# A change to a kernel

A Trainium2 kernel in Tile. Each change is traced through the code before it is run; then its result is given, and at the end why.

## The inputs

From the reference program:

~~~python
D_MODEL = 1024
BATCH = 1
SEQ = 512
DEPTH = 2
HEAD_DIM = 128
N_MEM_TOK = 256
MEM_HEADS = 4
MEM_W = MEM_HEADS * HEAD_DIM
A_GROUPS = ((128, 1), (512, 4), (2048, 16))
N_A_GROUPS = len(A_GROUPS)
A_HEADS = 8
A_W = A_HEADS * HEAD_DIM
B_Q_HEADS = 8
B_KV_HEADS = 2
B_GROUP = B_Q_HEADS // B_KV_HEADS
B_W = B_Q_HEADS * HEAD_DIM
B_KV_W = B_KV_HEADS * HEAD_DIM
MIX_W = A_W
BRANCH_W = MIX_W + MEM_W
IN_A = 3 * N_A_GROUPS * A_W + MEM_W + BRANCH_W
IN_B = B_W + 2 * B_KV_W + MEM_W + BRANCH_W
ROPE_THETA = 500000.0
ROT_DIM_A = HEAD_DIM // 4
AXIAL_THETA = 10000.0
GRID_W = 64
Q_BLOCK = 128
EPS = 1e-6
N_A = (DEPTH + 1) // 2
N_B = DEPTH // 2
kernel_name = 'hybrid_dilated_axial_gqa_encoder'
_drawn_inputs = setup_inputs
def setup_inputs(seed: int = 0) -> dict:
    key = jax.random.key(seed)
    ks = jax.random.split(key, 16)
    nrm = jax.random.normal
    f32 = jnp.float32
    return {
        'x': nrm(ks[0], (BATCH, SEQ, D_MODEL), f32),
        'mem': nrm(ks[1], (BATCH, N_MEM_TOK, D_MODEL), f32),
        'norm_g': 1.0 + 0.01 * nrm(ks[2], (DEPTH, D_MODEL), f32),
        'mem_norm_g': 1.0 + 0.01 * nrm(ks[3], (DEPTH, D_MODEL), f32),
        'w_mem_kv': nrm(ks[4], (DEPTH, D_MODEL, 2 * MEM_W), f32) * D_MODEL ** -0.5,
        'mem_qn_g': 1.0 + 0.01 * nrm(ks[5], (DEPTH, HEAD_DIM), f32),
        'mem_kn_g': 1.0 + 0.01 * nrm(ks[6], (DEPTH, HEAD_DIM), f32),
        'w_out': nrm(ks[7], (DEPTH, BRANCH_W, D_MODEL), f32) * BRANCH_W ** -0.5,
        'w_in_a': nrm(ks[8], (N_A, D_MODEL, IN_A), f32) * D_MODEL ** -0.5,
        'qn_a': 1.0 + 0.01 * nrm(ks[9], (N_A, N_A_GROUPS, HEAD_DIM), f32),
        'kn_a': 1.0 + 0.01 * nrm(ks[10], (N_A, N_A_GROUPS, HEAD_DIM), f32),
        'w_in_b': nrm(ks[11], (N_B, D_MODEL, IN_B), f32) * D_MODEL ** -0.5,
        'qn_b': 1.0 + 0.01 * nrm(ks[12], (N_B, HEAD_DIM), f32),
        'kn_b': 1.0 + 0.01 * nrm(ks[13], (N_B, HEAD_DIM), f32),
    }
def setup_inputs(seed=0):
    import zlib
    import numpy as np
    out = dict(_drawn_inputs(seed))
    spreads = {}
    factors = {'norm_g': 8.0,
     'mem_norm_g': 8.0,
     'mem_qn_g': 8.0,
     'mem_kn_g': 8.0,
     'qn_a': 8.0,
     'kn_a': 8.0,
     'qn_b': 8.0,
     'kn_b': 8.0}
    for name, (base, spread) in spreads.items():
        noise = np.random.default_rng([zlib.crc32(name.encode()), seed]).standard_normal(out[name].shape)
        drawn = base * np.exp(spread * noise) if base else spread * noise
        out[name] = __import__('jax').numpy.asarray(drawn.astype(out[name].dtype))
    for name, factor in factors.items():
        out[name] = (out[name] * factor).astype(out[name].dtype)
    return out
~~~

## The kernel

This version passes the check below. Parts that the changes do not touch are left out, as marked.

~~~python
import math
from contextlib import ExitStack
import numpy as np
import concourse.bass as bass
import concourse.tile as tile
from concourse import mybir
from concourse._compat import with_exitstack
F32 = mybir.dt.float32
F32R = mybir.dt.float32r
AF = mybir.ActivationFunctionType
ALU = mybir.AluOpType
AX = mybir.AxisListType
PSUM = bass.MemoryType.PSUM
DRAM = bass.MemoryType.DRAM
D, S, NM = 1024, 512, 256
# ... lines 16 to 18 left out
NBIG, NM4, NS2, SCRATCH = 7, 23, 14, 2048
RING, LEAD = 4, 2
BULK, ACTIVE, SET_AT, WARM, MEM_B, PREP_Y, ACC_AT, PREP_B, HALF, SET_B = 2, 2, 15, 1, 12, 1, 4, 1, {"a": 3, "b": 3, "o": 0}, 1
MEM_STEP = 1, 1
MEM_D = 4
PD = 2
EO = 2, 2, 1, 2, 2, 1
# ... lines 26 to 35 stand in the diff
        self.urgent = []
        self.bulk = []
        self.after = []
        self.first = []
        self.banks = []
    def release(self, gen, delay):
        self.banks.append([self.slot + delay, gen])
    def free(self):
        due = [t for t in self.banks if t[0] <= self.slot + 1]
        self.banks = [t for t in self.banks if t[0] > self.slot + 1]
        for _, gen in due:
            try:
                self.urgent.append([self.slot + 1 + max(1, next(gen)), gen])
            except StopIteration:
                pass
    def spawn(self, gen, delay=0):
        self.urgent.append([self.slot + delay, gen])
    def later(self, gen, delay=0):
        self.bulk.append([self.slot + delay, gen])
    def late(self, f):
        self.after.append(f)
    def soon(self, f):
        self.first.append(f)
# ... lines 59 to 67 left out
    def tick(self, bulk=None):
        self.slot += 1
        self._begin()
        for t in list(self.urgent):
            if t[0] <= self.slot:
                self._step(self.urgent, t)
        n = bulk or BULK
        for t in self.bulk[:ACTIVE]:
            if n and t[0] <= self.slot:
                self._step(self.bulk, t)
                n -= 1
        for f in self.after:
            f()
        self.after = []
    def half(self):
# ... lines 83 to 88 left out
        self.after = []
# ... lines 90 to 94 left out
def trunk_kernel(ctx: ExitStack, tc: tile.TileContext, x, mem, wall, norm_g, mem_norm_g, gcol,
                 qn_a, kn_a, qn_b, kn_b, ident_d, mask_d, tab_a, tab_b, out):
    nc = tc.nc
    V, A, G, T = nc.vector, nc.scalar, nc.gpsimd, nc.tensor
    pool = ctx.enter_context(tc.tile_pool(name="pool", bufs=1))
    small = ctx.enter_context(tc.tile_pool(name="small", bufs=8))
    psum = ctx.enter_context(tc.tile_pool(name="psum", bufs=4, space=PSUM))
    dram = ctx.enter_context(tc.tile_pool(name="dram", bufs=4, space=DRAM))
    ctx.enter_context(tc.manual_schedule())
    drv = Driver()
    def big(dt=F32, name="big"):
        return pool.tile([128, 2048], dt, tag="big", name=name, bufs=NBIG)
    def m4(dt=F32, name="m4"):
        return pool.tile([128, 1024], dt, tag="m4", name=name, bufs=NM4)
    def s2(dt=F32, name="s2"):
        return pool.tile([128, 512], dt, tag="s2", name=name, bufs=NS2)
    def pj(name="pj"):
        return psum.tile([128, 512], F32, tag="pj", name=name, bufs=4)
    def at(name="at"):
        return psum.tile([128, 512], F32, tag="at", name=name, bufs=4)
    def sm(n, name):
        return small.tile([128, n], F32, tag="sm%d" % n, name=name)
    def split(hi, lo, src, act=True):
        if act:
            A.copy(hi, src)
        else:
            V.tensor_copy(hi, src)
        V.tensor_tensor(lo, src, hi.bitcast(F32), ALU.subtract)
    def mm3(o, lh, ll, rh, rl, start, stop):
        T.matmul(o, lh, rh, start=start, stop=False, skip_group_check=True)
        T.matmul(o, lh, rl, start=False, stop=False, skip_group_check=True)
        T.matmul(o, ll, rh, start=False, stop=stop, skip_group_check=True)
    def mm_early(o, a, b, c, d, start):
        T.matmul(o, a, b, start=start, stop=False, skip_group_check=True)
        T.matmul(o, c, d, start=False, stop=False, skip_group_check=True)
    def mm_late(o, a, b, stop):
# ... lines 131 to 139 stand in the diff
            self.users = {}
            g = 0
            for c in SEQ:
                kind, d = PLAN[c], sum(pieces(k) for k in PLAN[:c])
                base = len(self.items)
                if kind in GROUPS:
                    units, nb = GROUPS[kind]
                    for u in range(units):
                        for x in (2 * u, 2 * u + 1):
                            self.items.append((c, "P", x))
                            self.last.append(g + (u + 1) * nb - 1)
                            self.allocs.append(((c, "P", x), d, kind))
                            self.users[c, "P", x] = 1
                            d += 1
# ... lines 154 to 169 stand in the diff
            assert sum(pieces(k) for k in PLAN) == wall.shape[0]
            self.g = -1
            self.live = 0
            self.tile, self.load_at, self.at, self.lo_at = {}, {}, {}, {}
            self.n_hi = self.n_lo = self.taken = 0
            self.op, self.hi_at = [], []
        def use(self, key):
            if key[1] == "T4":
                key = (key[0], "21", key[2])
            self.users[key] -= 1
            if not self.users[key]:
                self.live -= 1
        def dma(self, most=9):
            while self.allocs and self.live < KEEP[self.allocs[0][2]] and most:
                most -= 1
                key, d, _ = self.allocs.pop(0)
                self.live += 1
                self.tile[key] = m4(name="wl")
                self.load_at[key] = self.g
                if key[1][0] != "T":
                    self.at[key] = self.g
                nc.sync.dma_start(self.tile[key], wall[d])
        def ripe(self, at, key, force, n=None):
            return key in at and (force or self.g - at[key] >= (LEAD if n is None else n))
        def sum(self, force=False, want=None):
            for n, (key, d) in enumerate(self.sums[:8]):
                if want and key != want:
                    continue
                c, k, x = key
                if k == "T1" and c >= T1_DMA:
                    if not self.ripe(self.load_at, key, force):
                        continue
                    G.dma_start(self.tile[key], wall[d], accum_op=ALU.add)
                elif k == "T1":
                    if not (self.ripe(self.load_at, key, force) and self.ripe(self.at, (c, "11", x), force)):
                        continue
                    V.tensor_tensor(self.tile[key], self.tile[key], self.tile[c, "11", x], ALU.add)
                    self.use((c, "11", x))
                elif k == "T2":
                    if not (self.ripe(self.load_at, key, force) and self.ripe(self.at, (c, "T1", x), force, 1 if c < T1_DMA else None)):
                        continue
                    G.dma_start(self.tile[key], self.tile[c, "T1", x], accum_op=ALU.add)
                    self.use((c, "T1", x))
                elif k == "T3":
                    if not self.ripe(self.load_at, key, force):
                        continue
                    G.dma_start(self.tile[key], wall[d], accum_op=ALU.add)
                else:
                    if not (self.ripe(self.lo_at, (c, "21", x), force, 1) and self.ripe(self.at, (c, "T2", x), force)):
                        continue
                    self.tile[key] = self.tile[c, "21", x]
                    G.dma_start(self.tile[key], self.tile[c, "T2", x], accum_op=ALU.add)
                    self.use((c, "T2", x))
                self.at[key] = self.g
                self.sums.pop(n)
                return True
            return False
        def hi(self, force=False):
            i = self.n_hi
            if i >= len(self.items) or not self.ripe(self.at, self.items[i], force, 1 if self.items[i][1] == "T1" and self.items[i][0] < T1_DMA else None):
                return False
            if i >= RING and self.last[i - RING] > self.g - (not force and self.items[i - RING][1] != "P"):
# ... lines 232 to 234 left out
            wo = pool.tile([128, 1024], F32R, tag="wo", name="wo", bufs=RING)
            A.copy(wh, self.tile[self.items[i]])
            self.hi_at.append(self.g)
            self.op.append((wh, wo))
            return True
        def lo(self):
            i = self.n_lo
            self.n_lo += 1
            wh, wo = self.op[i]
            key = self.items[i]
            V.tensor_tensor(wo, self.tile[key], wh.bitcast(F32), ALU.subtract)
            self.lo_at[key] = self.g
            self.use(key)
        def ready(self, n):
            while self.n_lo < n:
                if self.n_hi == self.n_lo:
                    key = self.items[self.n_hi]
                    if key not in self.at:
                        self.dma()
                    while key not in self.at:
                        assert self.sum(True, key) or self.sum(True), (self.g, key)
# ... lines 256 to 273 left out
    def chunk(units, nb, group, evac, pre=None):
        ps = [None] * nb
        for u in range(units):
            w = []
            for h, l in (W.take(), W.take()):
                w += [(h[:, k * 512:(k + 1) * 512], l[:, k * 512:(k + 1) * 512]) for k in range(2)]
            for b in range(nb):
                if u == 0:
                    ps[b] = pj()
                if pre:
                    pre(u, b)
                group(w, u, b, ps[b])
                drv.free()
                if u == units - 1:
                    drv.release(evac(b, ps[b]), 2)
                W.advance()
# ... lines 290 to 302 stand in the diff
                yield from ev("22", u, snap["s5", u])
        def diff(u):
            if (u, "22") not in snap:
                c = snap[u, "22"] = snap["s5", u]
                V.tensor_tensor(c, c, snap["s3", u], ALU.subtract)
        def add(q, name, u, b):
# ... lines 309 to 349 stand in the diff
                        drv.release(f(*arg, u, bank[s][u]), d)
                drv.tick()
    def rstd_of(ss, n):
        r = sm(n, "rstd")
        e = sm(n, "mse")
        G.tensor_scalar(e, ss, EPS, None, ALU.add)
        G.tensor_tensor(r, e, half[:, 0:n], ALU.pow)
# ... lines 357 to 363 left out
    half = pool.tile([128, 8], F32, name="half")
    ones = tabs[0:1, 0:128]
    V.memset(half, -0.5)
    V.memset(ones, 1.0)
    A.activation(small.tile([128, 1], F32, tag="sm1", name="warm"), half[:, 0:1], AF.Exp)
    class Act:
        def __init__(self, n):
            per = 1024 // n
            self.tiles = [[m4(F32R, "act").rearrange("p (k t) -> p k t", k=per) for _ in range(8 // per)] for _ in range(2)]
            self.part = [[t[:, k] for t in ts for k in range(per)] for ts in self.tiles]
            self.per = per
        def block(self, part, j, cs):
            return self.tiles[part][4 * j // self.per][:, 4 * j % self.per:4 * j % self.per + 4, cs]
    def norm_1(xb, both=False):
        ss = sm(2, "ss")
        for j in range(2):
            jk = s2(name="sq")
            if both and j:
                V.tensor_tensor_reduce(jk, xb[j], xb[j], 1.0 / 1024.0, 0.0, ALU.mult, ALU.add, ss[:, j:j + 1])
            else:
                A.activation(jk, xb[j], AF.Square, scale=1.0 / 32.0, accum_out=ss[:, j:j + 1])
        r, e = sm(1, "rstd"), sm(1, "mse")
        G.tensor_tensor(e, ss[:, 0:1], ss[:, 1:2], ALU.add)
        return rstd_of(e, 1)
    def norm_2(xb, r, row, js=(0, 1)):
        for j in js:
            V.scalar_tensor_tensor(xb[j], xb[j], r, row[j], ALU.mult, ALU.mult)
    def turn4(src, hi, lo, mid=None):
# ... lines 392 to 400 left out
    def norm_3(xb, dst, c0, j):
        cs = slice(c0, c0 + 128)
# ... lines 403 to 406 left out
    def proj_t(act, sels, evac, pre=None):
        def group(w, u, b, p):
            for k in range(4):
                kk = 4 * u + k
                mm_early(p, sels[b](act, 0, kk), w[k][0], sels[b](act, 1, kk), w[k][0], kk == 0)
            for k in range(4):
                kk = 4 * u + k
                mm_late(p, sels[b](act, 0, kk), w[k][1], kk == 7)
        chunk(2, len(sels), group, evac, pre)
    part = {}
# ... lines 417 to 420 left out
    def slot(H, k, c):
# ... lines 422 to 425 left out
        cs = slice(c * 128, (c + 1) * 128)
        return part[k][:, 0, :, cs], part[k][:, 1, :, cs]
    def first_t(H, top, c):
        ps = [(k, turn4(top[j], *slot(H, k, c))) for k, j in (("12", 1), ("11", 0))]
        for k, p in ps:
            A.copy(whole(k, c), p)
    def diffs_t(H, low, c):
        f22 = whole("22", c)
        A.copy(f22, turn4(low[1], None, None))
        p = turn4(low[0], None, None)
        yield 1
        s1, s3 = whole("S1", c), whole("S3", c)
        V.tensor_tensor(s1, p, f22, ALU.subtract)
        V.tensor_tensor(s3, full["11", c], p, ALU.subtract)
        split(*slot(H, "S1", c), s1)
    def rest_t(H, c, ds):
        def put(k, f):
            hi, lo = slot(H, k, c)
            A.copy(hi, f)
            drv.late(lambda: V.tensor_tensor(lo, f, hi.bitcast(F32), ALU.subtract))
        s1, s2_, s4, s3, f22 = [full.pop((k, c)) for k in ("S1", "11", "12", "S3", "22")]
        V.tensor_tensor(s2_, s1, s2_, ALU.subtract)
        V.tensor_tensor(s4, s4, s2_, ALU.add)
        put("S2", s2_)
        yield ds[0]
        put("S4", s4)
        yield ds[1]
        put("S3", s3)
        yield ds[2]
        put("22", f22)
        yield 1
# ... lines 457 to 474 left out
    def halves(t):
        return [t[:, 0:512], t[:, 512:1024]]
# ... lines 477 to 479 left out
        rows[name] = halves(t)
# ... lines 481 to 510 left out
    def mem_kv(layer, M, pre=None):
        kt_ = [m4(F32R, "kmT").rearrange("p (h t) -> p h t", h=4) for _ in range(2)]
        vt_ = [m4(F32R, "vm").rearrange("p (b e) -> p b e", b=2) for _ in range(2)]
        def ev_k(b, p):
            r = head_sq(p)
            def rest():
# ... lines 517 to 519 left out
                cs = slice(b * 128, (b + 1) * 128)
# ... lines 521 to 542 left out
    def mem_attn(qm, km, vm, put, step):
        sc, pr, pts, tp, oo = {}, {}, {}, {}, {}
        def score(i):
            h, b2 = divmod(i, 2)
            sp = sc[i] = at("sm").rearrange("p (b k) -> p b k", b=2)
            for j in range(2):
                cs = slice((2 * b2 + j) * 128, (2 * b2 + j + 1) * 128)
# ... lines 550 to 560 left out
        def scale(i):
            _, _, rd, pp = pr[i]
            for j in range(2):
                A.activation(pp[:, j], pp[:, j], AF.Copy, scale=rd[:, j:j + 1])
        def turn(i):
            pp = pr.pop(i)[3]
            pt2 = m4(F32R, "pmT").rearrange("p (a k q) -> p a k q", a=2, k=2)
            pts[i] = [pt2[:, 0], pt2[:, 1]]
            pt = tp[i] = at("pmt").rearrange("p (k q) -> p k q", k=2)
# ... lines 570 to 572 left out
        def hi(i):
            A.copy(pts[i][0], tp[i])
        def lo(i):
            V.tensor_tensor(pts[i][1], tp.pop(i), pts[i][0].bitcast(F32), ALU.subtract)
        def pv(i):
            h, b2 = divmod(i, 2)
            p = pts.pop(i)
            if b2 == 0:
                oo[h] = at("om")
            o, hs = oo[h][:, b2 * 256:b2 * 256 + 256], slice(h * 128, (h + 1) * 128)
            for k in range(2):
                mm_early(o, vm[0][:, k, hs], p[0][:, k], vm[1][:, k, hs], p[0][:, k], k == 0)
            for k in range(2):
                mm_late(o, vm[0][:, k, hs], p[1][:, k], k == 1)
        def out_(i):
            h, b2 = divmod(i, 2)
            if b2:
                os = put(h)
                A.copy(os, oo.pop(h))
# ... lines 592 to 618 stand in the diff
                i, j = int(q[0]) - 1, int(q[1]) - 1
                h0, ts = first + 2 * j, slice(i * 256, (i + 1) * 256)
                def load():
                    o = s2(name="og")
                    nc.sync.dma_start(o.rearrange("p (h t) -> p h t", h=2), od[h0:h0 + 2, :, ts].rearrange("h p t -> p h t"))
                    return o
                o = load() if {h0, h0 + 1} <= o_done else None
                th = s2(name="th")
                A.activation(th, t, AF.Tanh, scale=0.5)
                yield 1
                V.scalar_tensor_tensor(t, th, 1.0, t, ALU.add, ALU.mult)
                yield 1
                if not o:
                    while not {h0, h0 + 1} <= o_done:
                        yield 1
                    o = load()
                    yield 1
                if g < 2:
                    V.tensor_tensor(yf[g][j][:, i * 512:(i + 1) * 512], t, o, ALU.mult)
# ... lines 638 to 652 stand in the diff
                while not {(g, i, j) for g, i in gi for j in range(2)} <= y_done:
                    yield 1
            def put(k, src):
                t = big(F32R, "y" + k)
                for j in range(2):
                    js = slice(j * 512, (j + 1) * 512)
                    lo = t[:, 1024 + j * 512:1024 + (j + 1) * 512]
                    A.copy(t[:, js], src[j])
                    V.tensor_tensor(lo, src[j], t[:, js].bitcast(F32), ALU.subtract)
                YW[k] = t.rearrange("p (a k t) -> p a k t", a=2, k=4)
            while None in yf:
                yield 1
            a11, a21, a12, a22 = [[yf[g][j][:, i * 512:(i + 1) * 512] for j in range(2)] for g in range(2) for i in range(2)]
            yield from wait((1, 0))
            put("12", a12)
            yield 1
            yield from wait((0, 0))
            put("11", a11)
            yield 1
            yield from wait((0, 1), (1, 1))
            s1 = [s2(name="ys") for _ in range(2)]
            for j in range(2):
                V.tensor_tensor(s1[j], a21[j], a22[j], ALU.subtract)
            yield 1
            put("S1", s1)
            yield 1
            for j in range(2):
                V.tensor_tensor(s1[j], s1[j], a11[j], ALU.subtract)
            yield 1
            put("S2", s1)
            yield 2
            for j in range(2):
                V.tensor_tensor(a12[j], a12[j], s1[j], ALU.add)
            yield 1
            put("S4", a12)
            yield 1
            for j in range(2):
                V.tensor_tensor(a21[j], a11[j], a21[j], ALU.subtract)
            yield 1
# ... lines 692 to 716 stand in the diff
    mt = [m4(name="m") for _ in range(2)]
    nc.scalar.dma_start(ident, ident_d)
    row0 = m4(name="row0")[0:1, :]
    nc.sync.dma_start(row0, mem_norm_g[0:1, :])
    rows["m0"] = halves(row0)
    row1 = m4(name="row1")[0:1, :]
    nc.sync.dma_start(row1, norm_g[0:1, :])
    rows["x0"] = halves(row1)
# ... lines 725 to 728 left out
    tabA = s2(name="tabA")[:, 0:256].rearrange("p (b c d) -> p b c d", b=2, c=4)
    grA = s2(name="grA")[:, 0:192].rearrange("p (s c) -> p s c", s=6)
    nc.sync.dma_start(gc, gcol)
    for c in range(4):
        nc.sync.dma_start(xt[c], xv[c])
        if c % 2:
            W.dma(2)
    H, H2 = {}, {}
    xb = [halves(t) for t in xt]
    def prep():
        n = {}
        for c in range(5):
            if c < 4:
                n[c] = norm_1(xb[c])
            if c:
                norm_2(xb[c - 1], n[c - 1], rows["x"])
# ... lines 745 to 804 left out
    od = dram.tile([12, 128, S], F32, name="od", bufs=1)
    o_done = set()
# ... lines 807 to 830 left out
        yield from mem_attn(qm, km, vm, lambda h, t=None: put_od(8 + h, t), MEM_STEP[0])
    drv.later(mem_a())
    def head_chunk(h):
# ... lines 834 to 838 left out
        def ev(q, u, t):
            i, j = int(q[0]) - 1, int(q[1]) - 1
            b = 2 * i + u
            n, s0 = (2, 4) if j else (4, 0)
            r = head_sq(t, n)
            if j:
                A.copy(v12[:, b], t[:, 256:512].rearrange("p (a e) -> p a e", a=2))
            yield Y[0]
            xn = head_mul(t, r, n, dst=t)
            ta = small.tile([128, 4, 32], F32, tag="ta", name="ta", bufs=2)
            tb_ = small.tile([128, 4, 32], F32, tag="tb", name="tb", bufs=2)
            G.tensor_tensor(ta[:, 0:n], xn[:, 0:n, 0:32], ropeA[:, 0, b, s0:s0 + n], ALU.mult)
            G.tensor_tensor(tb_[:, 0:n], xn[:, 0:n, 0:32], ropeA[:, 1, b, s0:s0 + n], ALU.mult)
            yield Y[1]
            V.tensor_tensor(xn[:, 0:n, 0:16], ta[:, 0:n, 0:16], tb_[:, 0:n, 16:32], ALU.subtract)
            V.tensor_tensor(xn[:, 0:n, 16:32], ta[:, 0:n, 16:32], tb_[:, 0:n, 0:16], ALU.add)
            yield Y[2]
            p = transpose4(xn, n)
            cs = slice(b * 128, (b + 1) * 128)
            def put():
                if j:
                    A.activation(ks[:, 0, cs], p[:, 0], AF.Copy, scale=gk[:, 1:2])
                    V.tensor_scalar(ks[:, 1, cs], p[:, 1], gk[:, 2:3], None, ALU.mult)
                else:
                    A.copy(qs[:, :, cs], p[:, 1:3])
                    A.copy(qk0[:, 0].rearrange("p (a c) -> p c a", c=4)[:, b], p[:, 0])
                    V.tensor_scalar(qk0[:, 1].rearrange("p (a c) -> p c a", c=4)[:, b], p[:, 3], gk[:, 0:1], None, ALU.mult)
                n_done[0] += 1
            drv.late(put)
# ... lines 868 to 870 left out
    def attn_a(h, qk0, qs, ks, v12, n_done):
        while n_done[0] < 8:
            yield 1
        st = small.tile([128, 2, 2, 4], F32, tag="st", name="st", bufs=2)
        prob = [m4(name="p").rearrange("p (b k) -> p b k", b=4) for _ in range(2)]
        todo = []
        def exps():
            for o, b, c0, c1 in todo:
                A.activation(prob[o][:, b, c0:c1], prob[o][:, b, c0:c1], AF.Exp, bias=st[:, o, 0, b:b + 1],
                             scale=-1.0, accum_out=st[:, o, 1, b:b + 1])
# ... lines 881 to 883 left out
        for o in range(2):
            new = []
            for b2 in range(2):
                sp = at("sa").rearrange("p (b k) -> p b k", b=2)
                mine = []
                for i in range(2):
                    b = 2 * b2 + i
                    cs = slice(b * 128, (b + 1) * 128)
# ... lines 892 to 957 left out
        def scale(o):
# ... lines 959 to 961 left out
        def turn(o):
# ... lines 963 to 968 left out
            for i, part in enumerate(parts):
# ... lines 970 to 972 left out
                def copy(pt=pt, i=i):
                    if o:
                        (V.tensor_copy if i else A.copy)(pts[o][:, i], pt)
                    else:
                        js = slice(i * 512, (i + 1) * 512)
                        split(pts[0][0][:, js], pts[0][1][:, js], pt)
# ... lines 979 to 983 left out
        def pv(o):
            oo = at("oo")
            if o:
                for b in range(4):
                    cs = slice(b * 128, (b + 1) * 128)
                    for k in range(2):
                        T.matmul(oo[:, cs], v12[:, b, k], pts[o][:, k, cs], start=(k == 0), stop=(k == 1), skip_group_check=True)
            else:
                vh, vl = v0s
                for m in range(4):
                    ms = slice(m * 256, (m + 1) * 256)
                    q = oo[:, (m - 1) * 128:(m + 1) * 128] if m else oo.rearrange("p (b t) -> p b t", b=4)[:, 0:4:3]
                    mm3(q, vh[:, m], vl[:, m], pts[0][0][:, ms], pts[0][1][:, ms], m == 0, m == 3)
            def comb():
                if o:
                    A.copy(rs, oo)
                else:
                    V.tensor_tensor(rs.rearrange("p (b a) -> p b a", b=4), oo.rearrange("p (a b) -> p b a", b=4),
                                    rs.rearrange("p (b a) -> p b a", b=4), ALU.add)
            drv.late(comb)
        scale(1)
        yield Y[6]
        scale(0)
        turn(1)
        yield Y[7] + (h == 7)
        turn(0)
        v0s = split_v0()
        yield Y[8]
        pv(1)
        yield Y[9]
# ... lines 1014 to 1045 stand in the diff
    grB = s2(name="grB")[:, 0:256].rearrange("p (a e) -> p a e", a=2)
    nc.sync.dma_start(grB[:, 0], qn_b.to_broadcast([128, 128]))
    nc.sync.dma_start(grB[:, 1], kn_b.to_broadcast([128, 128]))
    def setup_b():
        V.tensor_scalar(grB[:, 0], grB[:, 0], QS, None, ALU.mult)
        for qk in range(2):
            for cs_ in range(2):
# ... lines 1053 to 1056 left out
    drv.spawn(setup_b(), SET_B)
    od_b = dram.tile([12, 128, S], F32, name="odb", bufs=1)
    o_done_b = set()
    def put_ob(i, t=None):
        if t is None:
            return s2(name="o")
        nc.sync.dma_start(od_b[i], t)
        o_done_b.add(i)
    def turn_h(t):
        p = at("qT")
# ... lines 1067 to 1071 left out
    qm_b = [[m4(F32R, "qm").rearrange("p (h t) -> p h t", h=2) for _ in range(2)] for _ in range(2)]
# ... lines 1073 to 1087 left out
        yield from mem_attn(qm_b, km, vm, lambda h, t=None: put_ob(8 + h, t), MEM_STEP[1])
# ... lines 1089 to 1112 left out
    def ev_kv(q, u, t):
        i, j = int(q[0]) - 1, int(q[1]) - 1
        if j:
            hi, lo = [v[:, 2 * i:2 * i + 2] for v in vb]
            tv = t.rearrange("p (b e) -> p b e", b=2)
# ... lines 1118 to 1123 left out
    s_chunk(256, H2, ev_kv, half=HALF.get("kv"))
    qs_b = []
    def attn_b():
        sc, pr, pts, tp, rs, oo = {}, {}, {}, {}, {}, {}
        def score(i):
            h, b = divmod(i, 4)
            qh, ql = qs_b[h // 4]
            cs = slice(b * 128, (b + 1) * 128)
# ... lines 1132 to 1141 left out
        def scale(i):
            _, _, rd, pp = pr[i]
# ... lines 1144 to 1155 left out
        def lo(i):
            b2, j = divmod(i, 2)
            qs = slice(j * 128, (j + 1) * 128)
            V.tensor_tensor(pts[b2][1][:, :, qs], tp.pop(i), pts[b2][0][:, :, qs].bitcast(F32), ALU.subtract)
        def pv(i):
            h, b = divmod(i, 4)
            if b % 2:
                pT = pts.pop(i // 2)
                o = oo[i] = at("ob")[:, 0:256]
                es = slice(h // 4 * 128, h // 4 * 128 + 128)
                for k in range(4):
                    mm_early(o, vb[0][:, k, es], pT[0][:, k], vb[1][:, k, es], pT[0][:, k], k == 0)
                for k in range(4):
                    mm_late(o, vb[0][:, k, es], pT[1][:, k], k == 3)
        def out_(i):
# ... lines 1171 to 1173 left out
            if b % 2:
                A.copy(rs[h][:, (b - 1) * 128:(b + 1) * 128], oo.pop(i))
            if b == 3:
                put_ob(h, rs[h])
        yield from pipeline(32, (0, score, 0), (4, pv, 0), (3, turn, 0), (2, scale, 0), (1, exps, 0),
                            (0, top, 1), (1, recip, 1), (3, hi, 1), (3, lo, 1), (4, out_, 1),
                            ready=lambda i: n_rot[0] >= 8 + i // 16 * 4)
    for kvh in range(2):
        qh, ql = [[m4(F32R, "qb").rearrange("p (h t) -> p h t", h=2) for _ in range(2)] for _ in range(2)]
        def ev_q(q, u, t, kvh=kvh, qh=qh, ql=ql):
            i, j = int(q[0]) - 1, int(q[1]) - 1
            yield from ev_rot(t, 0, i, *[v[j][:, :, i * 256:(i + 1) * 256] for v in (qh, ql)], YB[kvh])
            n_rot[0] += 1
        qs_b.append((qh, ql))
# ... lines 1188 to 1206 stand in the diff
    return w.reshape(k // 256, 2, 128, 512).transpose(0, 2, 1, 3).reshape(k // 256, 128, 1024)
def _quarters(w):
    n = w.shape[1] // 2
    return [w[r * 512:(r + 1) * 512, c * n:(c + 1) * n].reshape(n // 256, 1024 // n, 128, n).transpose(0, 2, 1, 3).reshape(-1, 128, 1024)
            for r, c in ((1, 0), (0, 0), (0, 1), (1, 1))]
def _weights(w_in_a, w_in_b, w_mem_kv, w_out):
    wa, wb = w_in_a[0], w_in_b[0]
    out = []
    def cols(w, *starts, n=512):
        out.append(_pieces(np.concatenate([w[:, s:s + n] for s in starts], axis=1)))
# ... lines 1217 to 1224 left out
    for c in A_ORDER:
        if c.isdigit():
# ... lines 1227 to 1271 left out
def kernel(**inputs):
# ... lines 1273 to 1276 left out
    for name, a in _arrays(inputs).items():
        a = np.ascontiguousarray(a)
        arrays[f"in_{name}_dram"] = a
        args.append(nc.dram_tensor(f"in_{name}_dram", a.shape, mybir.dt.from_np(a.dtype), kind="ExternalInput").ap())
    args.append(nc.dram_tensor("out_0_dram", (S, D), F32, kind="ExternalOutput").ap())
# ... lines 1282 to 1285 left out
~~~

## The check

Each version is built for the chip and then run in the instruction-level simulator with its race detector on. The run must end, and the outputs must be finite and agree with the reference within bounds. A version can fail by a data race, a semaphore race, a deadlock, NaN or inf, wrong values, a read of memory that it has not written, or a refusal by the build. The simulator fills memory that was never written with NaN and refuses most reads of bytes that still belong to an earlier tile. Tile gives a tile its slot at its first write; tiles of one tag take their slots in the order in which the code first writes them, while other ready work may be reordered; a deadlock over slots is found when the kernel is built. The race detector takes semaphore waits and drains, with what follows from them, as order. Queue order serves between TensorE's matmuls and transposes, except in the row-tile case below; on another engine it does not order a compute instruction's write after an earlier compute instruction's read, whatever the distance. It also counts as data races, when nothing orders them, two engines on one PSUM bank and 32-partition quadrant, reads included; two matmuls from different row tiles of one tiling mode into one bank and quadrant; and two Pool instructions in which different Q7 cores both read or both write the same 16 partitions, the cores being counted from each operand's start partition. A wait on an engine's compute instruction covers its earlier compute instructions. Most reads of SBUF or PSUM bytes last written under another tensor's name are refused, padding included.

## Change 1, to the kernel above

~~~diff
--- before.py
+++ after.py
@@ -26,10 +26,10 @@
 YB = {"m": (2, 2), "k": (1, 1, 1), 0: (1, 2, 1), 1: (1, 2, 1)}
 Y = [3, 2, 2, 2, 3, 2, 2, 1, 1, 1]
 A_ORDER = "01234567mab"
-PLAN = ["W2"] + ["T2"] * 2 + ["W1", "W2s"] + ["W2" if c.isdigit() else "W1" for c in A_ORDER[1:]] + ["W2"] + ["O1"] * 2 + ["T2b"] * 2 + ["W1bs"] + ["W1b"] * 6 + ["W2b"] + ["O1"] * 2
+PLAN = ["W2"] + ["T2"] * 2 + ["W1", "W2s"] + ["W2" if c.isdigit() else "W1" for c in A_ORDER[1:]] + ["W3"] + ["T2b"] * 2 + ["W1bs"] + ["W1b"] * 6 + ["W3b"]
 SEQ = [1, 2, 0] + list(range(3, len(PLAN)))
-T1_DMA = 17
-KEEP = {"T2": 8, "T2b": 6, "O1": 6, "W1": 9, "W2": 10, "W2s": 9, "W1bs": 9, "W1b": 7, "W2b": 9}
+T1_DMA = 16
+KEEP = {"T2": 8, "T2b": 6, "W3": 12, "W3b": 12, "W1": 9, "W2": 10, "W2s": 9, "W1bs": 9, "W1b": 7, "W2b": 9}
 class Driver:
     def __init__(self):
         self.slot = 0
@@ -131,9 +131,11 @@
         T.matmul(o, a, b, start=False, stop=stop, skip_group_check=True)
     ORDER = ("21", "11", "T1", "T2", "22", "T3", "T4")
     LOADS = (("21", "21"), ("11", "11"), ("T1", "12"), ("T2", "22"), ("22", "22"), ("T3", "12"))
-    GROUPS = {"T2": (2, 2), "T2b": (2, 2), "O1": (1, 4)}
+    GROUPS = {"T2": (2, 2), "T2b": (2, 2)}
+    NARROW, OUT = ("W1", "W1b", "W1bs"), ("W3", "W3b")
+    LATE = {"11": 8, "21": 9, "12": 10, "22": 11}
     def pieces(kind):
-        return 2 * GROUPS[kind][0] if kind in GROUPS else 4 if kind in ("W1", "W1b", "W1bs") else 8
+        return 2 * GROUPS[kind][0] if kind in GROUPS else 4 if kind in NARROW else 12 if kind in OUT else 8
     class Weights:
         def __init__(self):
             self.items, self.last, self.need, self.allocs, self.sums = [], [], [], [], []
@@ -154,16 +156,19 @@
                         self.need += [base + 2 * u + 2] * nb
                     g += units * nb
                 else:
-                    n = 1 if kind in ("W1", "W1b", "W1bs") else 2
-                    at = {k: d + i * n for i, k in enumerate(("21", "11", "12", "22"))}
-                    self.allocs += [((c, k, x), at[q] + x, kind) for k, q in LOADS for x in range(n)]
+                    m = 1 if kind in NARROW else 2
+                    n = 3 if kind in OUT else m
+                    at = {(k, x): d + i * m + x for i, k in enumerate(("21", "11", "12", "22")) for x in range(m)}
+                    if kind in OUT:
+                        at.update({(k, 2): d + v for k, v in LATE.items()})
+                    self.allocs += [((c, k, x), at[q, x], kind) for k, q in LOADS for x in range(n)]
                     for k in ORDER:
                         for x in range(n):
                             self.items.append((c, k, x))
                             self.last.append(g)
                             self.need.append(len(self.items))
                             if k[0] == "T":
-                                self.sums.append(((c, k, x), at["11" if k == "T1" else "22"] + x))
+                                self.sums.append(((c, k, x), at["11" if k == "T1" else "22", x]))
                             if k != "T4":
                                 self.users[c, k, x] = 1 if k in ("22", "T3") or k == "11" and c >= T1_DMA else 2
                             g += 1
@@ -290,13 +295,23 @@
                 drv.tick()
     n_half = [0]
     PRODUCTS = (("12", 0, True), ("11", 1, True), ("S1", 0, True), ("S2", 1, False), ("S4", 0, False), ("S3", 1, False), ("22", 0, True))
-    def s_chunk(n, act, ev, tokens=True, pre=None, half=False, soon=False):
+    def s_chunk(n, act, ev, tokens=True, half=False, soon=False, more=None, base=None):
         units, per = n // 256, 1024 // n
         bank, snap = [None, None], {}
         def keep(name, u, b):
+            if base and name == "s3":
+                t = snap[name, u] = base.tile(u)
+                V.tensor_tensor(t, b, t, ALU.add)
+                c = snap[u, "22"] = snap["s5", u]
+                V.tensor_tensor(c, c, b, ALU.subtract)
+                yield 1
+                yield from ev("22", u, c)
+                return
             t = snap[name, u] = s2(name="sn")
-            A.copy(t, b)
-            yield 1
+            A.activation(t, b, AF.Copy, scale=-1.0 if base and name == "s2" else 1.0)
+            yield 1
+            if base:
+                base.add(name, u, t)
             if name == "s3":
                 diff(u)
                 yield 1
@@ -309,41 +324,44 @@
             t = snap[name, u]
             if name == "s3":
                 diff(u)
-            V.tensor_tensor(t, b, t, ALU.subtract if q == "12" else ALU.add)
+            V.tensor_tensor(t, b, t, ALU.subtract if q == "12" and not base else ALU.add)
             yield 1
             yield from ev(q, u, t)
         after = ((keep, "z"), (add, "11", "z"), (keep, "s5"), (keep, "s2"), (add, "12", "s2"), (keep, "s3"), (add, "21", "s3"))
         for i, (a, s, fresh) in enumerate(PRODUCTS):
-            while a not in act:
-                drv.tick()
             if fresh:
                 bank[s] = [pj() for _ in range(units)]
-            for x in range(units):
+            groups = units if more is None else 3
+            for x in range(groups):
                 wh, wo = [t.rearrange("p (k c) -> p k c", c=n) for t in W.take()]
-                ah, al = act[a][:, 0], act[a][:, 1]
+                src = act if x < units else more
+                while a not in src:
+                    drv.tick()
+                ah, al = src[a][:, 0], src[a][:, 1]
+                x0, end = (x * per, 3) if more is None else (x % units * per, None if x < units else per - 1)
                 def regions():
                     for b in range(2):
                         o = bank[s][b] if units == 2 else bank[s][0][:, b * 256:(b + 1) * 256]
                         for k in range(per):
-                            yield b, k, x * per + k, slice(b * 128, (b + 1) * 128), o
+                            yield b, k, x0 + k, slice(b * 128, (b + 1) * 128), o
                 for b, k, kk, bs, o in regions():
                     if half and b and k == per // 2:
                         n_half[0] += 1
                         if n_half[0] % half == 0:
                             drv.half()
-                    st = fresh and kk == 0 and (units == 2 or b == 0)
+                    st = fresh and x == 0 and kk == 0 and (units == 2 or b == 0)
                     if tokens:
                         mm_early(o, ah[:, kk, bs], wh[:, k], al[:, kk, bs], wh[:, k], st)
                     else:
                         mm_early(o, wh[:, k, bs], ah[:, kk], wh[:, k, bs], al[:, kk], st)
                 for b, k, kk, bs, o in regions():
                     if tokens:
-                        mm_late(o, ah[:, kk, bs], wo[:, k], kk == 3)
+                        mm_late(o, ah[:, kk, bs], wo[:, k], kk == end)
                     else:
-                        mm_late(o, wo[:, k, bs], ah[:, kk], kk == 3)
+                        mm_late(o, wo[:, k, bs], ah[:, kk], kk == end)
                 drv.free()
                 W.advance()
-                if x == units - 1:
+                if x == groups - 1:
                     f, *arg = after[i]
                     for u in range(units):
                         d = 2 if f is keep else 2 + u + (units == 1 and i == 6 and not soon)
@@ -592,27 +610,9 @@
                 put(h, os)
         yield from pipeline(8, (0, score, 0), (4, pv, 0), (3, turn, 0), (2, scale, 0), (1, exps, 0),
                             (0, top, 1), (1, recip, 1), (3, hi, 1), (3, lo, 1), (4, out_, 1), step=step)
-    def out_rest(ys, acc, done, evac):
-        for n in range(2):
-            def group(w, u, b, p):
-                cs = slice(b * 128, (b + 1) * 128)
-                while any(y is None for y in ys):
-                    drv.tick()
-                for k in range(4):
-                    mm_early(p, ys[k][0][:, cs], w[k][0], ys[k][0][:, cs], w[k][1], k == 0)
-                for k in range(4):
-                    mm_late(p, ys[k][1][:, cs], w[k][0], k == 3)
-            def ev(b, p, n=n):
-                V.tensor_tensor(acc[b][n], p, acc[b][n], ALU.add)
-                yield 1
-                while (n, b) not in done:
-                    yield 1
-                yield from evac(n, b, acc[b])
-            chunk(1, 4, group, ev)
     def gates(od, o_done):
-        ys, yf, y_done, YW = [None] * 4, [None, None], set(), {}
+        yf, yl, y_done, YW, YL = [None, None], {}, set(), {}, {}
         def gate(H, first, g, half=False):
-            yt = [[m4(F32R, "y").rearrange("p (h t) -> p h t", h=2) for _ in range(2)] for _ in range(2)] if g == 2 else None
             if g < 2:
                 yf[g] = [m4(name="yf") for _ in range(2)]
             def ev(q, u, t):
@@ -638,15 +638,7 @@
                     y_done.add((g, i, j))
                     return
                 V.tensor_tensor(t, t, o, ALU.mult)
-                yield 1
-                tv = t.rearrange("p (h t) -> p h t", h=2)
-                A.copy(yt[j][0][:, :, ts], tv)
-                yield 1
-                V.tensor_tensor(yt[j][1][:, :, ts], tv, yt[j][0][:, :, ts].bitcast(F32), ALU.subtract)
-                y_done.add((g, i, j))
-                if {(2, 0, j), (2, 1, j)} <= y_done:
-                    for k in range(2):
-                        ys[2 * j + k] = (yt[j][0][:, k], yt[j][1][:, k])
+                yl[i, j] = t
             s_chunk(256, H, ev, tokens=False, half=half, soon=g == 2)
         def prep_y():
             def wait(*gi):
@@ -692,25 +684,60 @@
             put("S3", a21)
             yield 2
             put("22", a22)
-        return gate, prep_y, YW, ys
-    def out_proj(YW, ys, src, evac, tiles, half=False):
-        acc, done = {}, set()
-        def load():
-            for i in range(2):
-                for u, t in enumerate(tiles()):
-                    nc.sync.dma_start(t, src[2 * i + u])
-                    acc[2 * i + u] = halves(t)
-                yield 2
+        def prep_l():
+            def put(k, src):
+                t = m4(F32R, "yl")
+                A.copy(t[:, 0:512], src)
+                V.tensor_tensor(t[:, 512:1024], src, t[:, 0:512].bitcast(F32), ALU.subtract)
+                YL[k] = t.rearrange("p (a k t) -> p a k t", a=2, k=2)
+            def wait(*ij):
+                while not set(ij) <= set(yl):
+                    yield 1
+            yield from wait((0, 0))
+            put("11", yl[0, 0])
+            yield from wait((0, 1))
+            put("12", yl[0, 1])
+            yield from wait((1, 1), (1, 0))
+            a11, a12, a21, a22 = yl[0, 0], yl[0, 1], yl[1, 0], yl[1, 1]
+            s1 = s2(name="ls")
+            V.tensor_tensor(s1, a21, a22, ALU.subtract)
+            yield 1
+            put("S1", s1)
+            yield 1
+            V.tensor_tensor(s1, s1, a11, ALU.subtract)
+            yield 1
+            put("S2", s1)
+            yield 1
+            V.tensor_tensor(a12, a12, s1, ALU.add)
+            yield 1
+            put("S4", a12)
+            yield 1
+            V.tensor_tensor(a21, a11, a21, ALU.subtract)
+            yield 1
+            put("S3", a21)
+            yield 1
+            put("22", a22)
+        return gate, prep_y, prep_l, YW, YL
+    class Base:
+        def __init__(self, src):
+            self.src, self.tiles = src, {}
+        def part(self, i, j, u):
+            return self.src[2 * i + u][:, j * 512:(j + 1) * 512]
+        def load(self):
+            for u in range(2):
+                self.tiles[u] = s2(name="xb")
+                nc.sync.dma_start(self.tiles[u], self.part(1, 0, u))
+            yield 1
+        def tile(self, u):
+            return self.tiles[u]
+        def add(self, name, u, t):
+            G.dma_start(t, self.part(*{"z": (0, 0), "s2": (0, 1), "s5": (1, 1)}[name], u), accum_op=ALU.add)
+    def out_proj(YW, YL, src, evac, half=False):
+        base = Base(src)
         def ev(q, u, t):
-            b, n = 2 * (int(q[0]) - 1) + u, int(q[1]) - 1
-            while b not in acc:
-                yield 1
-            G.dma_start(acc[b][n], t, accum_op=ALU.add)
-            yield 2
-            done.add((n, b))
-        drv.spawn(load(), ACC_AT)
-        s_chunk(512, YW, ev, half=half)
-        out_rest(ys, acc, done, evac)
+            yield from evac(2 * (int(q[0]) - 1) + u, int(q[1]) - 1, t)
+        drv.spawn(base.load(), ACC_AT)
+        s_chunk(512, YW, ev, half=half, more=YL, base=base)
     xv = x.rearrange("(p c) d -> c p d", c=4)
     xt = [m4(name="x") for _ in range(4)]
     rows = {}
@@ -1014,32 +1041,36 @@
         pv(0)
         yield 2
         put_od(h, rs)
-    gate, prep_y, YW, ys = gates(od, o_done)
+    gate, prep_y, prep_l, YW, YL = gates(od, o_done)
     for c in A_ORDER:
         if c.isdigit():
             drv.later(attn_a(int(c), *head_chunk(int(c))))
         else:
             if c == "b":
                 drv.spawn(prep_y(), PREP_Y)
+                drv.spawn(prep_l(), PREP_Y)
             gate(H, *{"m": (8, 0), "a": (0, 1), "b": (4, 2)}[c])
     x1d = dram.tile([4, 128, D], F32, name="x1d", bufs=1)
     row_load("x1", norm_g[1:2, :])
-    def ev_o(n, b, x1):
-        if n:
-            for j in range(2):
-                nc.sync.dma_start(x1d[b][:, j * 512:(j + 1) * 512], x1[j])
-            r = norm_1(x1)
-            yield EO[0]
-            norm_2(x1, r, rows["x1"])
-            yield EO[1]
-            if b < 2:
-                first_t(H2, x1, b)
-            else:
-                yield from diffs_t(H2, x1, b - 2)
-                yield EO[2]
-                yield from rest_t(H2, b - 2, EO[3:])
+    xr = {}
+    def ev_o(b, n, t):
+        nc.sync.dma_start(x1d[b][:, n * 512:(n + 1) * 512], t)
+        xr[b, n] = t
+        if (b, 1 - n) not in xr:
+            return
+        x1 = [xr.pop((b, k)) for k in range(2)]
+        r = norm_1(x1)
+        yield EO[0]
+        norm_2(x1, r, rows["x1"])
+        yield EO[1]
+        if b < 2:
+            first_t(H2, x1, b)
+        else:
+            yield from diffs_t(H2, x1, b - 2)
+            yield EO[2]
+            yield from rest_t(H2, b - 2, EO[3:])
     drv.spawn(mem_norm(1), MEM_B)
-    out_proj(YW, ys, xv, ev_o, lambda: [m4(name="acc") for _ in range(2)])
+    out_proj(YW, YL, xv, ev_o)
     ropeB = pool.tile([128, 2048], F32, tag="tabs", name="tabs", bufs=1).rearrange("p (a c b e) -> p a c b e", a=2, c=2, b=4)
     tb_raw = s2(name="tbraw").rearrange("p (c b e) -> p c b e", c=2, b=4)
     nc.sync.dma_start(tb_raw, tab_b.rearrange("p (c b e) -> p c b e", c=2, b=4))
@@ -1188,19 +1219,17 @@
         s_chunk(256, H2, ev_q, half=HALF.get(kvh))
         if kvh == 0:
             drv.later(attn_b())
-    gate, prep_y, YW, ys = gates(od_b, o_done_b)
+    gate, prep_y, prep_l, YW, YL = gates(od_b, o_done_b)
     gate(H2, 8, 0, HALF.get("m"))
     gate(H2, 0, 1, HALF.get("a"))
     drv.spawn(prep_y(), PREP_B)
+    drv.spawn(prep_l(), PREP_B)
     gate(H2, 4, 2, HALF.get("b"))
     ov = out.rearrange("(p c) d -> c p d", c=4)
-    def ev_o2(n, b, o):
-        nc.scalar.dma_start(ov[b][:, n * 512:(n + 1) * 512], o[n])
+    def ev_o2(b, n, t):
+        nc.scalar.dma_start(ov[b][:, n * 512:(n + 1) * 512], t)
         yield 1
-    def acc_b():
-        t = big(name="acc")
-        return t[:, 0:1024], t[:, 1024:2048]
-    out_proj(YW, ys, x1d, ev_o2, acc_b, HALF.get("o"))
+    out_proj(YW, YL, x1d, ev_o2, HALF.get("o"))
     drv.drain()
 def _pieces(w):
     k = w.shape[0]
~~~

### Trace

1. The diff in order.
- Plan: `W2`+`O1`+`O1` becomes `W3`/`W3b`; `T1_DMA` 17→16; `KEEP` 12 (m4 tag).
- `Weights`: three units per item, `LATE` piece indices.
- `s_chunk`: a third K group from `more`, and a residual `base` (s2, pj, accumulating DMAs).
- `out_rest` removed; gate 2 keeps `yl[i, j]` (s2) instead of writing `yt` (m4).
- New `prep_l` (seven m4 `yl`, one s2 `ls`) and `Base` (two s2 `xb`).
- `out_proj`, `ev_o`, `ev_o2` take half rows; the m4 and big `acc` tiles go.

2. Do the pieces still count and index right? The old total per layer is 8+2+2=12, and `12 if kind in OUT` keeps it, so the `wall.shape[0]` assertion is unmoved. An `O1` column half held two pieces, x=0,1, used as `w[k]`, k=0..3, against `ys[k]`. `_pieces` puts 256 rows by 512 columns in each. Pieces 8 and 9 are therefore rows 0-255 and 256-511 of columns 0-511, that is 11 and 21; 10 and 11 are 12 and 22. `LATE` says exactly this. The piece layout (k=2, c=512) is the one `wh` is rearranged to.

3. `T1_DMA`: the old plan had W2 at 15, O1 at 16 and 17, and T2b at 18. Now W3 is 15, T2b 16-17, W1bs 18. With 16, W3 still takes the vector path and every later Strassen item the DMA path, as before. The `"11"` user counts follow the same test.

4. Can `KEEP` 12 block itself? Loads run 21×3, 11×3, T1×3, T2×3: twelve live. The items 21 and 11 are then consumed and T1's sum uses 11, so the three 11 tiles fall to zero users and live is 9. The 22 loads follow. T1 falls after its item and T2's sum; T3 then loads. T4 aliases 21, and `use` maps it back. Items, `last` and `g` advance once per x, which matches `range(groups)`, 21 takes per chunk.

5. Matmul groups with `units=2, per=2`. x=0: `x0`=0, kk 0,1; x=1: kk 2,3; x=2: `x0`=0, kk 0,1 of `YL`, `end`=1. Start needs `x == 0 and kk == 0`, so the third group does not restart the bank; for x<2 `end` is None and stop stays false. With `more` None, `(x * per, 3)` restores the old values. Each bank holds its own pj tile, so no second start clears another group's bits, the rule the Trainium skill's PSUM page gives.

6. Signs. With z=A12B21, C11 = z + bank. C12 was bank − s2; now t = −s2 + base and C12 = b + t. C22 was s5 − s3; now `c = (s5 + base) - b`. C21 was b + s3; now the `xb` tile gets `b` added, then the second bank. Bases (0,0), (0,1), (1,1) and the loaded (1,0) match. `add` calls `diff(u)` for s3, but `(u, "22")` is already in snap, so no second subtraction happens.

7. Is the accumulate emitted before its consumer? If z is released at slot s, due s+2, the next group's `free()` at s+1 emits the copy and queues the rest at s+3. The x=1 tick of product 11 reaches s+3 and emits `base.add`. `add` is released only at x=2 and emitted later. The same spacing serves s2→12; s5 has longer. The copy, DMA and read of one SBUF tile are ordered by the generated semaphores. GpSimd is the issuer, as the skill's DMA page requires for accumulation; the destination is SBUF, and `x` or `x1d` is DRAM.

8. Does `prep_l` build the right operands? S1=a21−a22, S2=S1−a11, S4=a12+S2, S3=a11−a21 repeat `prep_y`. a12 and a21 are overwritten after `put("12")` and after S1. `yl[i, j]` is (2 heads, 256 tokens), so i is the token half and j the K half; `(a k t)` with hi in the first 512 columns fits `src[a][:, 0]`.

9. Could the spin `while a not in src` wait on a bank that only `free()` releases? The first spin on YL is product 12, x=2, needing yl (0,0) and (0,1). Those gate additions come from products 11 and S4, freed while gate b still runs. (1,0) comes from gate product 22 with delay 2 (`soon`), due at the first `free()` of out_proj, x=0. Product 12 x=0 needs only `YW`. The wait for `o_done` is served by ticks. No cycle closes here.

10. PSUM slots: four pj tiles, pairs z, 11, S1, 22. S1 needs z's pair, whose copies are emitted in product 11's first group. The 22 pair needs the S4 reads, emitted during S3. The s3 `keep` reads bank 1 twice before any reuse. A vector instruction here has one PSUM input.

11. s2 slots (14). Early in out_proj: four yl, ls, up to two ys, two xb, two z, two s5, about 13 if none is freed. But `prep_y` last reads ys about five slots after its waits, and s5 is written near group 10, so ys is gone first. Later: z, s2, s5, xb give eight. After `first_t` the z and s2 tiles end. If `whole` is a 512-wide s2 tile (its lines are left out), `diffs_t` adds three per block, reaching about 13 with grB; mem chunk temporaries could add. This cannot be closed from the printed lines, and no printed line shows the limit crossed.

12. m4 slots (23): four `yt` and four `acc` go; seven `yl` come, each released by its product, and weights may hold 12. At the start, 12 + yf 4 + about 3 yl + row 1 is 20; yf then ends as yl grows. `mem_norm(1)` comes at 12 slots, when roughly half the yl are consumed; its allocation lines are left out. Tight, but no overrun is shown. In layer B `big` loses `acc`.

13. `ev_o`: the first half stores and returns; the second finds `(b, 1 - n)`, pops both and runs the norm on a list of two halves, the shape `norm_1` and `first_t` took before. `norm_2` overwrites tiles that the x1d DMA reads, a tracked write-after-read. All eight x1d halves are written in layer A before layer B's `Base` reads them. The output is written for all b, n through `ov`. The removed `done` waits guarded only `acc`, which is gone.

14. Weighing: algebra, indices, counts and emission order all close. The riskiest new access is the accumulating DMA into z, −s2 and s5; it closes by step 7's slot count. What remains is a possible slot deadlock in s2 or m4 behind unprinted allocations, possible but not shown. The forecast is a pass, with deadlock the main alternative.

Verdict before the run: it passes the check (chance of passing: 69 in 100).

### Result

The version deadlocked.

~~~text
DeadlockException: Deadlock detected!
Tile wl_10313 (needed by I-10314, InstDMACopy from kernel.py::196) is waiting for a slot of tag 'm4' of pool 'pool' (bufs=23); all of that tag's slots are held by kbT_8393, kbT_8394, qb_8709, qb_8711, qb_9172, qb_9173, qb_9174, qb_9175, vb_8395, vb_8396, wl_10018, wl_10081, wl_10154, wl_10247, wl_10303, wl_10305, wl_10307, wl_10309, wl_10311, wl_9495, wl_9886, yf_9608, yf_9609.
Tile ptb_10394 (needed by I-10395, InstMatmult from kernel.py::1183) is waiting for a slot of tag 'at' of pool 'psum' (bufs=4); all of that tag's slots are held by ob_10323, ptb_10338, sb_10319, sb_10390.
If the tiles on a line above must be live at the same time, raise bufs= for their tag or give some of them another tag.
  line 1311, in kernel: with tile.TileContext(nc) as tc:
~~~

## Trying a fix

Line 196 is the weight load. Its m4 line lists 11 `wl`, two `kbT`, two `vb`, six `qb` and two `yf`: 23 slots, and `wl_10313` would be the twelfth weight. Once `W3b` heads `allocs`, `dma` fills `live` to `KEEP["W3b"]` = 12, though layer B attention still holds its queries. The loads 10303 to 10313 look like that burst. `attn_b` likely also needs two m4 tiles for a `pts` pair, which come after it; `ptb_10394` then waits for an `at` bank, and TensorE cannot free weights or queries. The change replaced `W2b` at 9 by `W3b` at 12. Besides the 12 other tiles and the likely pair, 23 slots leave 9 weights, so a repair restores 9. Layer A's `W3` was not what stopped, since layer B tiles were already written.

~~~diff
--- before.py
+++ after.py
@@ -30,5 +30,5 @@
 SEQ = [1, 2, 0] + list(range(3, len(PLAN)))
 T1_DMA = 16
-KEEP = {"T2": 8, "T2b": 6, "W3": 12, "W3b": 12, "W1": 9, "W2": 10, "W2s": 9, "W1bs": 9, "W1b": 7, "W2b": 9}
+KEEP = {"T2": 8, "T2b": 6, "W3": 12, "W3b": 9, "W1": 9, "W2": 10, "W2s": 9, "W1bs": 9, "W1b": 7, "W2b": 9}
 class Driver:
     def __init__(self):
~~~

At the failing point 12 other tiles, 9 weights and a pair in `pts` make 23. Three-unit items still advance: `21`, `11` and `T1` fill nine places, the consumed `11` tiles admit `T2`, and the finished `T1` tiles admit `22`; at the `22` item six are live. Later `yl` tiles take the room of the removed `yt`. Remaining risks are the s2 count in layer B and an access that the deadlock hid; neither shows in the printed lines, so a pass is likelier. Chance of passing: 77 in 100.

The patched version passed the check.

The run confirms that `KEEP["W3b"]` at 9 removes the deadlock and lets the three-unit items advance; it does not prove the likely `pts` pair, which rests on left-out lines. "Later `yl` tiles take the room of the removed `yt`" is inexact: seven `yl` replace four `yt`. The patch cures the fault for the check and gives up three weights of prefetch in layer B; the patched version was not run on a chip.

## Why change 1 failed

The deciding rule comes from the check's text: tiles of one tag are first written in code order, so a weight load without a slot also holds back every later `m4` tile, whichever work needs it. `KEEP` bounds the weights alone and does not count attention tiles in the same tag. Before the change, the cap of 9 for `W2b` and 6 for `O1` protected these lines.

On a chip. The build stops while the instructions are being ordered, so no program exists and nothing reaches a chip.

On a chip. The build stops while the instructions are being ordered, so no program exists and nothing reaches a chip.

The trace in hindsight. Step 12 went wrong. It counted layer A's start and dismissed layer B with "In layer B `big` loses `acc`", but `big` is another tag and frees no `m4` slot. Step 4 asked "Can `KEEP` 12 block itself?" and tested the weights only against each other, not against `attn_b`. Of the two output items, its account of `11` ("T1's sum uses 11") holds for `W3` alone; `W3b` lies above `T1_DMA`, so its `11` has one user.

The printed code showed the danger: `qs_b` gathers eight `m4` tiles, `yf` up to four, and `KEEP` allowed twelve, 24 in all against `NM4` 23, before keys and values. That is a ceiling, not proof of simultaneous life, but `drv.later(attn_b())` makes an overlap possible, and the message showed it.

Step 9 looked for a cycle through PSUM, `YW`/`YL` and `o_done` alone, not through `m4` slots. Step 14 named slot deadlock in `m4` as a possibility, yet ranked it below a pass. The patched version changes only the cap for `W3b` and passes, so the cap was the line at fault.

To carry over. When a change raises a prefetch cap on a tag shared with other tiles, add the new cap to the other tiles that are live, and to those that must still be written before any of these can be freed, in every phase where the prefetch runs ahead, each layer separately. Compare the sum with that tag's `bufs`.
